# A change to a kernel

A Trainium2 kernel in Tile. Each change is traced through the code before it is run; then its result is given, and at the end why.

## The inputs

From the reference program:

~~~python
D_MODEL = 1024
BATCH = 1
SEQ = 512
DEPTH = 1
HEAD_DIM = 64
ROPE_DIM = HEAD_DIM // 4
ROPE_THETA = 500000.0
Q_BLOCK = 128
A_HEADS = 8
A_KV_RANK = 256
A_TOPK_MAX = 256
IDX_HEADS = 8
IDX_DIM = 32
IDX_ROPE = IDX_DIM // 4
B_PATTERNS = ((128, 1), (512, 4), (2048, 16))
B_HEADS_PER_GROUP = 4
B_HEADS = B_HEADS_PER_GROUP * len(B_PATTERNS)
N_EXPERTS = 64
TOP_K = 8
N_GROUPS = 8
TOPK_GROUPS = 4
D_EXPERT = 256
D_SHARED = 256
ROUTED_SCALE = 2.5
MOE_BLOCK = 128
ALPHA = (2.0 * DEPTH) ** 0.25
BETA = (8.0 * DEPTH) ** -0.25
LN_EPS = 1e-5
RMS_EPS = 1e-6
IN_SIZES = (A_HEADS * HEAD_DIM, A_KV_RANK, ROPE_DIM, IDX_HEADS * IDX_DIM, IDX_DIM, IDX_HEADS,
            B_HEADS * HEAD_DIM, B_HEADS * HEAD_DIM, B_HEADS * HEAD_DIM, D_MODEL, D_MODEL)
IN_TOTAL = sum(IN_SIZES)
V_COL_BLOCK = 8
kernel_name = 'hybrid_dsa_dilated_moe_deepnorm'
~~~

The reference program's inputs, by name, type and shape:

~~~text
x: float32 [1, 512, 1024]
positions: int32 [1, 512]
w_in: float32 [1, 1024, 5432]
b_gate: float32 [1, 2048]
g_kv: float32 [1, 256]
w_uk: float32 [1, 256, 8, 48]
w_uv: float32 [1, 256, 8, 64]
w_branch_a: float32 [1, 512, 1024]
w_branch_b: float32 [1, 256, 1024]
w_o: float32 [1, 1024, 1024]
ln1_g: float32 [1, 1024]
ln1_b: float32 [1, 1024]
w_router: float32 [1, 1024, 64]
router_bias: float32 [1, 64]
w1_e: float32 [1, 64, 1024, 256]
w3_e: float32 [1, 64, 1024, 256]
w2_e: float32 [1, 64, 256, 1024]
ws1: float32 [1, 1024, 256]
ws3: float32 [1, 1024, 256]
ws2: float32 [1, 256, 1024]
ln2_g: float32 [1, 1024]
ln2_b: float32 [1, 1024]
~~~

## The kernel

This version passes the check below. Parts that the changes do not touch are left out, as marked.

~~~python
import math
from contextlib import ExitStack
import numpy as np
import concourse.bass as bass
import concourse.tile as tile
from concourse import mybir
F32 = mybir.dt.float32
F32R = mybir.dt.float32r
BF16 = mybir.dt.bfloat16
I32 = mybir.dt.int32
AF = mybir.ActivationFunctionType
OP = mybir.AluOpType
AX = mybir.AxisListType
PSUM = bass.MemoryType.PSUM
DRAM = bass.MemoryType.DRAM
S, D = 512, 1024
NE = 64
N_STAT = 4
N_SOLO = 2
N_TILE = N_STAT + N_SOLO + (NE - N_STAT - N_SOLO) // 2
ALPHA = 2.0 ** 0.25
NEG = -1.0e30
FILL = -3.0e38
REPL = -3.4e38
MAGIC = 12582912.0
TWO_PI = 6.283185307179586
# ... lines 27 to 29 left out
PI_LIM = 3.1415925
_C = {}
# ... lines 32 to 36 left out
NCST = _n
NCST1 = _C["ident"][0]
def const_pack():
# ... lines 40 to 42 left out
    def put(k, v):
        c[:, _C[k][0]:_C[k][1]] = v
# ... lines 45 to 62 left out
    put("rq", np.where((np.arange(128) // 64)[None, :] == (np.arange(128) // 64)[:, None], np.tile(rq, 2)[None], -7.0))
# ... lines 64 to 73 left out
    def kp(w):
        k = w.shape[0] // 128
        return np.ascontiguousarray(w.reshape(k, 128, -1).transpose(1, 0, 2))
# ... lines 77 to 115 left out
def hybrid_layer_kernel(tc, xT, xn, pos, w_idx, w_blk, w_uk, w_uv, w_ab, w_o, w_r, w_s13, w_s2, w_e, ln, b_gate,
# ... lines 117 to 119 left out
    V, A, T, G = nc.vector, nc.scalar, nc.tensor, nc.gpsimd
    mm = T.matmul
    cpool = es.enter_context(tc.tile_pool(name="cpool", bufs=1))
    pages = es.enter_context(tc.tile_pool(name="pages", bufs=16))
    spp = es.enter_context(tc.tile_pool(name="spp", bufs=3))
    xtp = es.enter_context(tc.tile_pool(name="xtp", bufs=2))
    w4 = es.enter_context(tc.tile_pool(name="w4", bufs=2))
    w2 = es.enter_context(tc.tile_pool(name="w2", bufs=7))
    sm = es.enter_context(tc.tile_pool(name="sm", bufs=2))
    ppj = es.enter_context(tc.tile_pool(name="ppj", bufs=4, space=PSUM))
    pss = es.enter_context(tc.tile_pool(name="pss", bufs=2, space=PSUM))
    pst = es.enter_context(tc.tile_pool(name="pst", bufs=1, space=PSUM))
    pso = es.enter_context(tc.tile_pool(name="pso", bufs=1, space=PSUM))
    dpool = es.enter_context(tc.tile_pool(name="dpool", bufs=1, space=DRAM))
    def page(shape, dt=F32, name="pg"):
        return pages.tile([128] + shape, dt, name=name, tag="g")
    def page_x(shape, dt=F32, name="px"):
        return xtp.tile([128] + shape, dt, name=name, tag="x")
    def t4(shape, dt=F32, name="t4"):
        return w4.tile([128] + shape, dt, name=name, tag="a")
    def t2(shape, dt=F32, name="t2"):
        return w2.tile([128] + shape, dt, name=name, tag="a")
    def small(shape, name, dt=F32, bufs=2):
        return sm.tile([128] + shape, dt, name=name, tag=name, bufs=bufs)
    def pj(name="pj"):
        return ppj.tile([128, 512], F32, name=name, tag="pj")
    def ps_s(name="ps_s"):
        return pss.tile([128, 512], F32, name=name, tag="s")
    def ps_t(dt=F32, n=512, name="ps_t"):
        return pst.tile([128, n], dt, name=name, tag="t")
    def ps_o(name="ps_o"):
        return pso.tile([128, 512], F32, name=name, tag="o")
    def weave(a, na, b, nb):
        acc = 0.0
        for _ in a:
            acc += nb / na
            while acc >= 1.0:
                acc -= 1.0
                next(b, None)
    def drain(g):
        for _ in g:
            pass
    xh = [page([4, 512], F32R, name=f"xh{i}") for i in range(2)]
    xl = [page([4, 512], F32R, name=f"xl{i}") for i in range(2)]
    def split_to(hi, lo, raw, eng=None):
        A.copy(hi, raw)
        (eng or V).tensor_tensor(lo, raw, hi, op=OP.subtract)
# ... lines 167 to 169 left out
    def load_x(i):
        xr = page([4, 512], name="xr")
        for q in range(4):
            nc.sync.dma_start(xr[:, q], xT[:, 4 * i + q])
            split_to(xh[i][:, q], xl[i][:, q], xr[:, q])
            yield
    c_all = cpool.tile([128, NCST - NCST1], F32, name="c_all")
# ... lines 177 to 179 left out
    tok_b = cpool.tile([128, 4, 2], BF16, name="tok_b")
    pos_i = cpool.tile([128, 8], I32, name="pos_i")
    bgh = cpool.tile([128, 16], F32, name="bgh")
    gkv = cpool.tile([128, 2], F32, name="gkv")
    rb = cpool.tile([128, NE], F32, name="rb")
    def C(k):
        a, b = _C[k]
        return c_t1[:, a:b] if b <= NCST1 else c_all[:, a - NCST1:b - NCST1]
    ident = C("ident")
    identr = cpool.tile([128, 128], F32R, name="identr")
    identb = cpool.tile([128, 128], BF16, name="identb")
    ut_b = cpool.tile([128, 128], BF16, name="ut_b")
    ones_b = cpool.tile([128, 128], BF16, name="ones_b")
# ... lines 193 to 204 left out
        V.tensor_scalar(bgh, bgh, 0.5, None, op0=OP.mult)
    sp_tags = [("sp", 3)]
    def work_tile(shape, dt, name):
        tag, bufs = sp_tags[0]
        sp_tags.append(sp_tags.pop(0))
        return spp.tile([128] + shape, dt, name=name, tag=tag, bufs=bufs)
    def parts(sp, a):
        return [sp[:, i].rearrange("p (a b) -> p a b", a=a) for i in range(2)]
    def split(raw, n, name="sp", eng=None, own=False):
        sp = page([2, n], F32R, name=name) if own else work_tile([2, n], F32R, name)
        hi, lo = parts(sp, raw.shape[1])
        split_to(hi, lo, raw, eng)
        return hi, lo
    feed, fed, ready = [], [0, 0, 0], []
    SPLITS, LOADS = 2, 4
# ... lines 220 to 222 left out
            def load(k=k, n=n, raw=[]):
                if not raw:
                    for _ in range(n if xload is not None else 0):
                        next(xload, None)
                    raw.append(page([n, N], name="raw"))
                    nc.sync.dma_start(raw[0], src[:, k:k + n])
                return raw[0]
# ... lines 230 to 251 left out
    def sub():
        if subs:
            lo, raw, hi = subs.pop(0)
            V.tensor_tensor(lo, raw, hi, op=OP.subtract)
    def x_nat(part, kt, c):
        return part[kt // 4][:, kt % 4, c * 128:(c + 1) * 128]
    def x_perm(part, kt, c):
        return part[kt // 4][:, kt % 4, c::4]
    def mm3(o_, ah, al, bh, bl, start, stop):
        mm(o_, lhsT=ah, rhs=bh, start=start, stop=False)
        mm(o_, lhsT=ah, rhs=bl, start=False, stop=False)
        mm(o_, lhsT=al, rhs=bh, start=False, stop=stop)
    late = []
    def flush():
        if late:
            next(late.pop(0), None)
# ... lines 268 to 290 left out
    def proj_tok(N, xsel, done):
        def prod(p_, kt, hi, lo, c):
            mm3(p_, xsel(xh, kt, c), xsel(xl, kt, c), hi, lo, kt == 0, kt == 7)
        return block(N, prod, done)
    cs = cpool.tile([128, 2, 8, 8], F32, name="cs")
    csi = cpool.tile([128, 2, 4, 4], F32, name="csi")
# ... lines 297 to 311 left out
        V.tensor_tensor(ang, ang, kk, op=OP.add)
# ... lines 313 to 315 left out
    def rope(q, H, nf, cos, sin):
        x = q.rearrange("p h (a f) -> p h a f", a=2)
        sh = [128, H, 2, nf]
        n = H * 2 * nf
        tmp = t2([2, n], name="rope")
        ta, tb = [tmp[:, i].rearrange("p (h a f) -> p h a f", h=H, a=2) for i in range(2)]
        V.tensor_tensor(ta, x, cos.unsqueeze(1).unsqueeze(1).broadcast_to(sh), op=OP.mult)
        V.tensor_tensor(tb, x, sin.unsqueeze(1).unsqueeze(1).broadcast_to(sh), op=OP.mult)
        V.tensor_tensor(x[:, :, 0], ta[:, :, 0], tb[:, :, 1], op=OP.subtract)
        V.tensor_tensor(x[:, :, 1], ta[:, :, 1], tb[:, :, 0], op=OP.add)
    def rsqrt(v, n, name):
        i_ = small([n], name + "_i", I32)
        V.tensor_single_scalar(i_, v.bitcast(I32), 1, op=OP.arith_shift_right)
        V.tensor_scalar(i_, i_, -1.0, float(0x5f3759df), op0=OP.mult, op1=OP.add)
        r_ = i_.bitcast(F32)
        q_ = small([n], name + "_q")
        for it in range(3):
# ... lines 333 to 338 left out
        return r_
    def rsqrt1(v, name):
        i_ = small([1], name + "_i", I32)
        V.tensor_single_scalar(i_, v.bitcast(I32), 1, op=OP.arith_shift_right)
        V.tensor_scalar(i_, i_, -1.0, float(0x5f3759df), op0=OP.mult, op1=OP.add)
        r_ = i_.bitcast(F32)
        vh = small([1], name + "_v")
        V.tensor_scalar(vh, v, -0.5, None, op0=OP.mult)
        for it in range(3):
            q_ = small([1], name + f"_q{it}")
            V.scalar_tensor_tensor(q_, r_, vh, r_, op0=OP.mult, op1=OP.mult)
            n_ = small([1], name + f"_n{it}")
            V.scalar_tensor_tensor(n_, q_, 1.5, r_, op0=OP.add, op1=OP.mult)
            r_ = n_
        return r_
    iqT = [page_x([4, 512], F32R, name=f"iqT{i}") for i in range(2)]
    iw_sb = cpool.tile([128, 4, 8], F32, name="iw_sb")
    ixs = {}
    def idx_done(c, ps):
        ix = t2([312], name="ix")
        A.copy(ix, ps[:, :312])
        ixs[c] = ix
    def idx_post():
        for c in range(4):
# ... lines 363 to 381 left out
            for h2 in range(2):
                pt = ps_t(F32R) if h2 else pso.tile([128, 512], F32R, name="ps_o", tag="o")
# ... lines 384 to 388 left out
            pt = pso.tile([128, 512], F32R, name="ps_o", tag="o")
# ... lines 390 to 415 left out
    def topk():
        for c in (1, 2, 3):
            acc = selb[c]
            for _ in range(16):
                m8 = small([8], "m8")
                V.max(out=m8, in_=acc)
                V.match_replace(out=acc, in_to_replace=m8, in_values=acc, imm_value=REPL)
                yield
            V.tensor_scalar(acc, acc, -3.2e38, NEG, op0=OP.is_gt, op1=OP.mult)
            chosen.add(c)
# ... lines 426 to 429 left out
    def ckv_done(c, ps):
        A.copy(ckr[:, c], ps[:, 0:256])
        A.copy(bv0[:, c], ps[:, 256:512])
        junk = t2([256], name="junk")
        V.tensor_tensor_reduce(out=junk, in0=ckr[:, c], in1=ckr[:, c], scale=1.0, scalar=0.0, op0=OP.mult,
                               op1=OP.add, accum_out=ssq[:, c:c + 1])
# ... lines 436 to 441 left out
        for _ in range(7):
# ... lines 443 to 451 left out
        def f(c, ps):
            qt = t2([8, 64], name="qt")
            A.copy(qt.rearrange("p h d -> p (h d)"), ps)
            yield
            rope(qt[:, :, 0:16], 8, 8, cs[:, 0, off + c], cs[:, 1, off + c])
            yield
            pt = ps_t()
            for j in range(4):
                T.transpose(pt[:, j * 128:(j + 1) * 128], qt[:, 2 * j:2 * j + 2].rearrange("p h d -> p (h d)"),
                            ident)
            A.copy(dst[:, :, c * 128:(c + 1) * 128], pt.rearrange("p (j q) -> p j q", j=4))
            yield
# ... lines 464 to 466 left out
    def uk_pieces():
        def load(uraw=[]):
            if not uraw:
                uraw.append(page([2, 2, 512], name="uraw"))
                nc.sync.dma_start(uraw[0][:, 0], w_uk)
                nc.sync.dma_start(uraw[0][:, 1], w_uv)
            return uraw[0]
        feed.extend((load, i, 1024, 0) for i in range(2))
    def ukuv():
        _, uh, ul = take()
# ... lines 477 to 484 left out
        _, uh, ul = take()
# ... lines 486 to 495 left out
    def gates(b):
        g_ = page([4, 512], name="gt")
        gt.append(g_)
        def prod(p_, kt, hi, lo, q):
            qs = slice(q * 128, (q + 1) * 128)
            mm3(p_, hi[:, qs], lo[:, qs], xh[kt // 4][:, kt % 4], xl[kt // 4][:, kt % 4], kt == 0, kt == 7)
        def done(q, p_):
            d = 2 * b + q % 2 + (8 if q >= 2 else 0)
            A.activation(g_[:, q], p_, AF.Tanh, scale=0.5, bias=bgh[:, d:d + 1])
        return block(512, prod, done)
    def along(b, n=1):
        for _ in range(n):
            next(b, None)
    def softmax_rows(ps, n, bias, mx, den, aw):
        nms = []
        for hh in range(2):
            V.tensor_tensor_reduce(out=aw[:, hh, :n], in0=ps[hh][:, :n], in1=bias, scale=1.0, scalar=-3.4e38, op0=OP.add,
                                   op1=OP.max, accum_out=mx[hh])
            nms.append(small([1], "nm", bufs=4))
            V.tensor_scalar(nms[hh], mx[hh], -0.125, None, op0=OP.mult)
        for hh in range(2):
            A.activation(aw[:, hh, :n], aw[:, hh, :n], AF.Exp, scale=0.125, bias=nms[hh], accum_out=den[hh])
# ... lines 518 to 534 left out
    def rows_of(aw, hh, n):
        return aw[:, 2, hh * n:(hh + 1) * n] if n <= 256 else aw[:, 2 + hh, :n]
    def att_tile():
        return spp.tile([128, 4, 512], F32, name="aw", tag="aw", bufs=2)
# ... lines 539 to 553 left out
    HALF = [slice(0, 64), slice(64, 128)]
    aoT = [None, None]
    def sparse_jobs():
        aoT[:] = [page([4, 512], F32R, name=f"aoT{i}") for i in range(2)]
        po = {}
        def job(c, j):
# ... lines 560 to 571 left out
            for hh in range(2):
                L = aw[:, hh, :n]
# ... lines 574 to 590 left out
    st0 = cpool.tile([128, 4, 2, 4], F32, name="st0")
    st1 = cpool.tile([128, 4, 2, 4], F32, name="st1")
    stn = cpool.tile([128, 4, 2, 4], F32, name="stn")
    boT = [None]
    ods = []
    def dilated_jobs(grp):
# ... lines 597 to 601 left out
        def job(c, j):
# ... lines 603 to 636 left out
            if j == 1:
                A.copy(od[:, grp, :, cc], po[c][:, :256].rearrange("p (j q) -> p j q", j=2))
        return [job(c, j) for c in range(4) for j in range(2)]
    def dilated_join():
        od = ods[0]
        std = dpool.tile([S, 8], F32, name="std")
        nc.sync.dma_start(std.rearrange("(i r) f -> i r f", r=4), st1.rearrange("p r a h -> p r (a h)"))
        nc.sync.dma_start(stn.rearrange("p c a h -> p c (a h)"), std.rearrange("(c p) f -> p c f", p=128))
        mj = small([4, 4], "mj", bufs=1)
        V.tensor_tensor(mj, st0[:, :, 0], stn[:, :, 0], op=OP.max)
        wgt = small([2, 4, 4], "wgt", bufs=1)
        V.tensor_tensor(wgt[:, 0], st0[:, :, 0], mj, op=OP.subtract)
        V.tensor_tensor(wgt[:, 1], stn[:, :, 0], mj, op=OP.subtract)
        A.activation(wgt, wgt, AF.Exp, scale=0.125)
        dj = small([2, 4, 4], "dj", bufs=1)
        V.tensor_tensor(dj[:, 0], wgt[:, 0], st0[:, :, 1], op=OP.mult)
# ... lines 653 to 658 left out
        for j in range(2):
            pw = []
            for g in range(2):
                p_ = ps_s()
                for c in range(4):
                    wx = t2([2, 64], name="wx")
                    V.tensor_copy(wx, wgt[:, g, c, 2 * j:2 * j + 2].unsqueeze(2).broadcast_to([128, 2, 64]))
                    T.transpose(p_[:, c * 128:(c + 1) * 128], wx.rearrange("p a b -> p (a b)"), ident)
                pw.append(p_)
            bo = t2([512], name="bo")
            V.tensor_tensor(bo, od[:, 0, j], pw[0], op=OP.mult)
            bo1 = t2([512], name="bo1")
            V.tensor_tensor(bo1.rearrange("p (i r) -> p i r", r=4), od[:, 1, j].rearrange("p (r i) -> p i r", r=4),
                            pw[1].rearrange("p (i r) -> p i r", r=4), op=OP.mult)
# ... lines 673 to 676 left out
    def ab_load(b):
        raw = page([6, 256], name="rab")
        nc.sync.dma_start(raw, w_ab[b])
        lo_ = t4([2, 512], F32R, name="spb")
        hb, lb = [lo_[:, i].rearrange("p (a b) -> p a b", a=2) for i in range(2)]
        ha = split(raw[:, 0:4], 1024, "spa")
        split_to(hb, lb, raw[:, 4:6])
        return ha, (hb, lb)
    def branches(b, sab):
        g_ = gt[b]
        hl = sab[b]
        for d in range(2):
            ds_ = slice(d * 128, (d + 1) * 128)
            pa, pb = ps_s(), (ps_t() if d == 0 else ps_o())
            for k in range(4):
                mm3(pa, hl[0][0][:, k, ds_], hl[0][1][:, k, ds_], aoT[0][:, k], aoT[1][:, k], k == 0, k == 3)
            yield
            for k in range(2):
                mm3(pb, hl[1][0][:, k, ds_], hl[1][1][:, k, ds_], boT[0][:, 0, k], boT[0][:, 1, k], k == 0, k == 1)
            if d == 0 and b < 3:
                sab.append(ab_load(b + 1))
            ga, gb = g_[:, d], g_[:, 2 + d]
            V.scalar_tensor_tensor(ga, ga, 1.0, pa, op0=OP.add, op1=OP.mult)
# ... lines 700 to 702 left out
            for t in range(2):
                tt = slice(256 * t, 256 * t + 256)
                A.activation(mh[t][:, kd], ga[:, tt], AF.Copy, scale=0.5)
                V.scalar_tensor_tensor(ml[t][:, kd], ga[:, tt], 0.5, mh[t][:, kd], op0=OP.mult, op1=OP.subtract)
            yield
    def expert_load(q, eid=None, eng=()):
        src = w_e[q:q + 1] if eid is None else w_e[bass.ds(nc.sync.value_load(eid[0:1, bass.ds(q, 1)], min_val=0,
                                                                             max_val=NE - 1), 1)]
        r = []
        for i in range(3):
            t_ = page([2048], name="we")
            (G if i in eng else nc.sync).dma_start(t_, src[:, :, i * 2048:(i + 1) * 2048].rearrange("a p f -> p (a f)"))
            r.append(t_)
        return r
    def xl_all():
        yield from load_x(0)
        yield from load_x(1)
        load_consts()
        yield
        rope_tables()
    xld = xl_all()
    pieces(w_idx, 312, (1, 1, 2, 2, 2), xld)
    for j in (0, 5, None, 1, 2, 3, 4, 6, 7, 8, 9):
        if j is None:
            uk_pieces()
        else:
            pieces(w_blk[j], 512)
    with tc.manual_schedule(engines={mybir.EngineType.SP}):
        drain(proj_tok(312, x_nat, idx_done))
        drain(xld)
    def fill():
        yield from proj_tok(512, x_nat, ckv_done)
# ... lines 735 to 743 left out
        bv12 = dst["bv12"] = page([4, 512], name="bv12")
        yield from proj_tok(512, x_perm, lambda c, ps: A.copy(bv12[:, c], ps))
        for b in range(4):
            yield from gates(b)
    with tc.manual_schedule(engines={mybir.EngineType.PE, mybir.EngineType.DVE}):
        f_ = fill()
        ip, cn, sc_, tk = idx_post(), ckv_norm(), scores(), topk()
        for n in range(16):
            next(f_)
            if n >= 4:
                along(ip)
        drain(ip)
        for n in range(16):
            next(f_)
            along(cn)
            if n >= 1:
                along(sc_)
        drain(cn)
        for n in range(34):
            next(f_)
            along(sc_)
            if n == 10:
                drain(sc_)
            if n > 10:
                along(tk)
        bursts(dilated_jobs(0), f_, lambda job: 2, tk)
        sj = sparse_jobs()
        bursts(sj, f_, lambda job: 3 if job in sj[12:] else 2, tk)
    with tc.manual_schedule(engines={mybir.EngineType.PE}):
        bursts(dilated_jobs(1), f_, lambda job: 2)
        dj_ = dilated_join()
        next(dj_)
        for _ in range(12):
            next(f_, None)
        for _ in range(2):
            next(dj_)
            for _ in range(2):
                next(f_, None)
        mh[:] = [page([8, 256], F32R, name=f"mh{i}") for i in range(2)]
        ml[:] = [page([8, 256], F32R, name=f"ml{i}") for i in range(2)]
        sab = [ab_load(0)]
        drain(f_)
        sp_tags[:] = [("sp", 3), ("aw", 2), ("sp", 3), ("aw", 2), ("sp", 3)]
        for b in range(4):
            drain(branches(b, sab))
    def ln_bcast(i, name, eng=None):
        t_ = page([2, D], name=name)
        (eng or nc.scalar).dma_start(t_, bass.AP(tensor=ln.tensor, offset=ln.offset + 2 * i * D, ap=[[0, 128], [1, 2 * D]]))
        return t_
    def layer_norm(z, gb, o_, name):
        bs = small([2, 6], name + "_bs")
        for i in range(2):
            V.bn_stats(bs[:, i], z[:, i * 512:(i + 1) * 512])
        mv = small([2], name + "_mv")
        V.bn_aggr(mv, bs)
        ve = small([1], name + "_ve")
        V.tensor_scalar(ve, mv[:, 1:2], 1e-5, None, op0=OP.add)
        r_ = rsqrt1(ve, name)
        V.scalar_tensor_tensor(z, z, mv[:, 0:1], gb[:, 0], op0=OP.subtract, op1=OP.mult)
        V.scalar_tensor_tensor(o_, z, r_, gb[:, 1], op0=OP.mult, op1=OP.add)
    wts = {}
    ln1 = ln_bcast(0, "ln1")
    h_sb = [page_x([2, D], name=f"h{i}") for i in range(2)]
    hT = []
    s13, s2 = [], []
    wr_sb = t2([8, NE], name="wr_sb")
    nc.scalar.dma_start(wr_sb, w_r)
    pos1 = cpool.tile([128, 4, N_TILE], F32, name="pos1")
    pos0 = cpool.tile([128, 4, N_STAT], F32, name="pos0")
    hD = dpool.tile([S, D], F32, name="hD")
    accD = dpool.tile([S, D], F32, name="accD")
    HQ = 1
    HV = 1
    YG = 0
    hz = [h_sb[1 - c // 2][:, c % 2] for c in range(4)]
    OST = (1,2,5,8)
    GA = 2
    FL = (4,2,1,5,0,2,1)
    wo_sp = []
    def wo_pieces():
        for half in range(2):
            for k in (0, 4):
                raw = page([4, 512], name="raw")
                nc.sync.dma_start(raw, w_o[half][:, k:k + 4])
                for j in (0, 2):
                    yield half, k + j, split(raw[:, j:j + 2], 1024, "wo", own=len(wo_sp) >= 5)
    def wo_tile(c):
        ct = slice(c % 2 * 128, c % 2 * 128 + 128)
        ps = [pj() for _ in range(2)]
        src = wo_pieces() if c == 0 else iter(wo_sp)
        for half, k, (hi, lo) in src:
            if c == 0:
                wo_sp.append((half, k, (hi, lo)))
            if k == 0:
                hs = slice(half * 512, (half + 1) * 512)
                xt_ = t2([512], name="xt_")
                nc.scalar.dma_start(xt_, xn[:, c, hs])
            for r in range(2):
# ... lines 842 to 847 left out
    xsel = cpool.tile([128, 4, 4, NE], BF16, name="xsel")
    def route(c):
        cc = slice(c * 128, (c + 1) * 128)
        pl = ps_s()
        for kt in range(8):
            mm(pl[:, :NE], lhsT=hT[c // 2][:, c % 2, kt], rhs=wr_sb[:, kt], start=(kt == 0), stop=(kt == 7))
        yield
        rt = t2([4, NE], name="rt")
        s_, bi, wr_ = rt[:, 0], rt[:, 1], rt[:, 2]
        A.activation(s_, pl[:, :NE], AF.Tanh, scale=0.5)
        V.tensor_scalar(s_, s_, 0.5, 0.5, op0=OP.mult, op1=OP.add)
        V.tensor_tensor(bi, s_, rb, op=OP.add)
# ... lines 860 to 866 left out
        V.max(out=top, in_=gs)
        V.memset(top[:, 4:8], -REPL)
        rk = small([8], "rk")
        V.match_replace(out=rk, in_to_replace=top, in_values=gs, imm_value=REPL)
        V.tensor_scalar(rk, rk, -3.2e38, NEG, op0=OP.is_gt, op1=OP.mult)
        V.tensor_tensor(bg, bg, rk.unsqueeze(2).broadcast_to([128, 8, 8]), op=OP.add)
        e8 = small([8], "e8")
        V.max(out=e8, in_=bi)
        V.match_replace(out=bi, in_to_replace=e8, in_values=bi, imm_value=REPL)
# ... lines 876 to 879 left out
        V.tensor_reduce(ws, s_, axis=AX.X, op=OP.add)
        V.reciprocal(ws, ws)
        V.tensor_scalar(s_, s_, ws, 2.5, op0=OP.mult, op1=OP.mult)
        V.tensor_copy(xsel[:, c, 1], s_)
        V.tensor_tensor(wr_, s_, xsel[:, c, 1], op=OP.subtract)
        V.tensor_copy(xsel[:, c, 2], wr_)
        V.tensor_tensor(wr_, wr_, xsel[:, c, 2], op=OP.subtract)
        V.tensor_copy(xsel[:, c, 3], wr_)
    def h_rows(c):
        layer_norm(hz[c], ln1, hz[c], "ln1")
        (nc.scalar if HQ else nc.sync).dma_start(hD[c * 128:(c + 1) * 128], hz[c])
        yield
        if c % 2 == 0:
            hT.append(page([2, 8, 128], name=f"hT{c // 2}"))
        for q in range(2):
            pt = ps_t() if q == 0 else ps_o()
            for k in range(4):
                kk_ = 4 * q + k
                T.transpose(pt[:, k * 128:(k + 1) * 128], hz[c][:, kk_ * 128:(kk_ + 1) * 128], ident)
            dst_ = hT[c // 2][:, c % 2, 4 * q:4 * q + 4].rearrange("p k t -> p (k t)")
            if q and c == 3 and HV:
                V.tensor_copy(dst_, pt)
            else:
                A.copy(dst_, pt)
        yield
        ro = route(c)
        yield next(ro)
        ya = t4([D], name="ya")
        if YG:
            G.tensor_scalar(ya, hz[c], ALPHA, None, op0=OP.mult)
        else:
            A.activation(ya, hz[c], AF.Copy, scale=ALPHA)
        nc.scalar.dma_start(accD[c * 128:(c + 1) * 128], ya)
        yield from ro
    def places(dst_, selx, n):
        pp = ps_o()
        for c in range(4):
            for c2 in range(c + 1):
                mm(pp[:, c * n:(c + 1) * n], lhsT=(ut_b if c2 == c else ones_b), rhs=selx[:, c2], start=(c2 == 0),
                   stop=(c2 == c))
        V.tensor_tensor(dst_, pp[:, :4 * n].rearrange("p (c e) -> p c e", c=4), selx, op=OP.mult)
    tws = cpool.tile([128, 4, N_STAT, 3], BF16, name="tws")
    def one_hot(pos_, i):
        oh = t2([4, 128], BF16, name="oh")
        V.tensor_tensor(oh, C("iota1").unsqueeze(1).broadcast_to([128, 4, 128]),
                        pos_[:, :, i].unsqueeze(2).broadcast_to([128, 4, 128]), op=OP.is_equal)
        return oh
    def slot_mm(oh, qs, tw_):
        pl = ps_o()
        if qs is None or tw_ is not None:
            for c in range(4):
                mm(pl[:, 0:2], lhsT=oh[:, c], rhs=tok_b[:, c], start=(c == 0), stop=(c == 3))
        if tw_ is not None:
            for c in range(4):
                mm(pl[:, 2:2 + 3 * len(qs)], lhsT=oh[:, c],
                   rhs=tw_[:, c, qs[0]:qs[0] + len(qs)].rearrange("p q a -> p (q a)"), start=(c == 0), stop=(c == 3))
        return pl
    def slot_rows(pl):
        lo_ = small([1], "li", bufs=4)
        V.tensor_scalar(lo_, pl[:, 1:2], 512.0, None, op0=OP.add)
        ii = small([1], "ii", I32, bufs=8)
        V.tensor_tensor(ii, pl[:, 0:1], lo_, op=OP.add)
        return ii
    def slot_weights(pl, n):
        wv = small([2], "wv", bufs=8)
        V.tensor_reduce(wv[:, :n], pl[:, 2:2 + 3 * n].rearrange("p (q a) -> p q a", a=3), axis=AX.X, op=OP.add)
        return wv
    def tile_list(oh, qs, tw_):
        pl = slot_mm(oh, qs, tw_)
        return [slot_rows(pl), slot_weights(pl, len(qs))]
    tiles = [[q] for q in range(N_STAT + N_SOLO)]
    tiles += [[q, q + 1] for q in range(N_STAT + N_SOLO, NE, 2)]
    lists = {}
    Pm = cpool.tile([128, 128], BF16, name="Pm")
    eid = cpool.tile([1, NE], I32, name="eid")
    tw = cpool.tile([128, 4, NE, 3], BF16, name="tw")
    selq = cpool.tile([128, 4, NE], BF16, name="selq")
    selt = cpool.tile([128, 4, N_TILE], BF16, name="selt")
    def order():
        seld = t2([4, 2, NE], BF16, name="seld")
        V.tensor_copy(seld, xsel[:, :, 0].unsqueeze(2).broadcast_to([128, 4, 2, NE]))
        pc = ps_o()
        for c in range(4):
            mm(pc[:, 0:NE], lhsT=ones_b, rhs=xsel[:, c, 0], start=(c == 0), stop=(c == 3))
        for c in range(4):
            mm(pc[:, NE:NE + 2], lhsT=seld[:, c].rearrange("p a e -> p (a e)"), rhs=ones_b[:, 0:2], start=(c == 0),
               stop=(c == 3))
        cn = small([NE + 2], "cn", bufs=1)
        A.copy(cn, pc[:, 0:NE + 2])
        V.memset(cn[:, 0:N_STAT], -1.0)
        own = cn[:, NE:NE + 1]
        b1 = small([NE], "b1", bufs=1)
        V.scalar_tensor_tensor(b1, cn[:, 0:NE], own, C("lte"), op0=OP.is_equal, op1=OP.mult)
        V.scalar_tensor_tensor(b1, cn[:, 0:NE], own, b1, op0=OP.is_gt, op1=OP.add)
        rk = small([1], "rke", bufs=1)
        V.tensor_reduce(rk, b1, axis=AX.X, op=OP.add)
        sc = C("stat")
        V.tensor_scalar(rk, rk, sc[:, 0:1], sc[:, 1:2], op0=OP.mult, op1=OP.add)
        V.tensor_scalar(Pm, C("rq"), rk, None, op0=OP.is_equal)
        ecol = small([1], "ecol", BF16, bufs=1)
        V.tensor_copy(ecol, sc[:, 2:3])
        yield
        pe = ps_o()
        mm(pe[0:1, 0:NE], lhsT=ecol[0:NE], rhs=Pm[0:NE, 0:NE], start=True, stop=True)
        V.tensor_copy(eid, pe[0:1, 0:NE])
        pt = ps_t(BF16, 1024)
        for c in range(4):
            for a in range(2):
                T.transpose(pt[:, (2 * c + a) * 128:(2 * c + a + 1) * 128],
                            xsel[:, c, 2 * a:2 * a + 2].rearrange("p a e -> p (a e)"), identb)
        xT_ = t2([1024], BF16, name="xselT")
        A.copy(xT_, pt)
        yield
        for a in range(2):
            pq = pj()
            for c in range(4):
                mm(pq[:, c * 128:(c + 1) * 128], lhsT=xT_[:, (2 * c + a) * 128:(2 * c + a + 1) * 128], rhs=Pm,
                   start=True, stop=True)
            pv = pq.rearrange("p (c b e) -> p c b e", c=4, b=2)
            if a == 0:
                A.copy(selq, pv[:, :, 0])
                V.tensor_copy(tw[:, :, :, 0], pv[:, :, 1])
            else:
                V.tensor_copy(tw[:, :, :, 1], pv[:, :, 0])
                A.copy(tw[:, :, :, 2], pv[:, :, 1])
        q0 = N_STAT + N_SOLO
        V.tensor_copy(selt[:, :, :q0], selq[:, :, :q0])
# ... lines 1007 to 1010 left out
    nbi = cpool.tile([1, NE + 1], I32, name="nbi")
    def spill():
        q0 = N_STAT + N_SOLO
        pc = ps_o()
        for c in range(4):
            mm(pc[0:1, 0:N_TILE], lhsT=ones_b[:, 0:1], rhs=selt[:, c], start=(c == 0), stop=(c == 3))
        nt = t2([3, N_TILE], name="nt")[0:1]
        for b in range(3):
            V.tensor_scalar(nt[:, b], pc[0:1, 0:N_TILE], 128.5 + 128.0 * b, None, op0=OP.is_gt)
# ... lines 1020 to 1023 left out
        V.tensor_copy(nbi[:, q0 + 1:NE:2], nt[:, 0, q0:])
        nm_ = t2([1], name="nmx")[0:1]
        V.tensor_reduce(nm_, nt[:, 0], axis=AX.X, op=OP.max)
        V.tensor_copy(nbi[:, NE:NE + 1], nm_)
    xgs, xts = {}, {}
    def gather_rows(ii, xg):
        G.indirect_dma_start(out=xg, out_offset=None, in_=hD[:, :],
                             in_offset=bass.IndirectOffsetOnAxis(ap=ii[:, 0:1], axis=0),
                             bounds_check=S - 1, oob_is_err=False)
        return xg
    def gather(i):
        xgs[i] = gather_rows(lists[i][0], xg2[i // 2 % (GA - 1)][:, i % 2])
    def xpose_to(xt, xg, q):
        pt = ps_t()
        for k in range(4):
            kk_ = 4 * q + k
            T.transpose(pt[:, k * 128:(k + 1) * 128], xg[:, kk_ * 128:(kk_ + 1) * 128], ident)
        split_to(xt[:, 0, 4 * q:4 * q + 4], xt[:, 1, 4 * q:4 * q + 4], pt.rearrange("p (k t) -> p k t", k=4))
    def xpose(i, q):
        if q == 0:
            xts[i] = page_x([2, 8, 128], F32R, name="xt")
        xpose_to(xts[i], xgs[i], q)
    def act_si(ph, w_):
        si = t2([256], name="si")
        A.activation(si, ph[:, 0:256], AF.Silu)
        V.scalar_tensor_tensor(si, si, w_, ph[:, 256:512], op0=OP.mult, op1=OP.mult)
        return si
    def act_t(si):
        pt = ps_o()
        for f in range(2):
            T.transpose(pt[:, f * 128:(f + 1) * 128], si[:, f * 128:(f + 1) * 128], ident)
        at = t2([2, 2, 128], F32R, name="at")
        split_to(at[:, 0], at[:, 1], pt[:, :256].rearrange("p (f t) -> p f t", f=2))
        return at
    def finish(ii, py, last=False):
        y = t4([D], name="y")
        for n in range(2):
            if n and last:
                V.tensor_copy(y[:, n * 512:(n + 1) * 512], py[n])
            else:
                A.copy(y[:, n * 512:(n + 1) * 512], py[n])
        G.indirect_dma_start(out=accD[:, :], out_offset=bass.IndirectOffsetOnAxis(ap=ii[:, 0:1], axis=0),
                             in_=y, in_offset=None, compute_op=OP.add, bounds_check=S - 1, oob_is_err=False)
    sh_si = {}
    def shared(c):
        cc = slice(c * 128, (c + 1) * 128)
        p_ = pj()
        for kt in range(8):
            mm(p_, lhsT=hT[c // 2][:, c % 2, kt], rhs=s13[kt // 4][:, kt % 4], start=(kt == 0), stop=(kt == 7))
            yield
        si = t2([256], name="si")
        A.activation(si, p_[:, :256], AF.Silu)
        V.tensor_tensor(si, si, p_[:, 256:], op=OP.mult)
        sh_si[c] = si
    def shared_out(c):
        pt = ps_o()
        for f in range(2):
            T.transpose(pt[:, f * 128:(f + 1) * 128], sh_si[c][:, f * 128:(f + 1) * 128], ident)
        at = t2([2, 128], name="ats")
        A.copy(at, pt[:, :256].rearrange("p (f t) -> p f t", f=2))
        yield
        y = t4([D], name="ys")
        for n in range(2):
            py = pj()
            for f in range(2):
                mm(py, lhsT=at[:, f], rhs=s2[0][:, f, n * 512:(n + 1) * 512], start=(f == 0), stop=(f == 1))
                yield
            A.copy(y[:, n * 512:(n + 1) * 512], py)
        G.dma_start(accD[c * 128:(c + 1) * 128], y, accum_op=OP.add)
    def shared_all():
        yield from shared(0)
        yield from shared(1)
        yield from shared_out(0)
        yield from shared(2)
        yield from shared_out(1)
        yield from shared(3)
        yield from shared_out(2)
        yield
        yield from shared_out(3)
    sh_rest = shared_all()
    def fill_sh(n):
        for _ in range(n):
            next(sh_rest, None)
    LOOK = 2
    SHE = 2
    OHP = 1
    AHEAD = 4
    def prefetch(q):
        if q < NE and q not in wts:
            wts[q] = expert_load(q, None if q < N_STAT else eid)
    WL = ((),(0,),(),(1,),())
    EG = (0,1,2)
    PL = 5
    tile_of = {q: i for i, tl in enumerate(tiles) for q in tl}
    steps = []
    TE = 0
    for q in range(NE + 1):
        if q == NE - 1 and TE:
            steps += [(q - 1, 4), (q - 1, 5)] + [(q, p_) for p_ in range(4)]
            continue
        for p_ in range(4):
            if q < NE:
                steps.append((q, p_))
            if q > 0 and p_ in (2, 3):
                steps.append((q - 1, 2 + p_))
    pieces, lpend = {}, []
    todo = iter(steps)
    def split_next(eng=None):
        st_ = next(todo, None)
        if st_ is None:
            return
        q, p_ = st_
        if p_ == 0 and eng is None:
            for j in range(q + AHEAD + 1):
                prefetch(j)
        wp = wts[q][p_ // 2].rearrange("p (k n) -> p k n", k=4)
        pieces[st_] = split(wp[:, 2 * (p_ % 2):2 * (p_ % 2) + 2], 1024, eng=eng)
    A.activation(small([1], "warm", bufs=1), ident[:, 0:1], AF.Silu)
    with tc.manual_schedule(engines={mybir.EngineType.PE, mybir.EngineType.SP, mybir.EngineType.Pool}):
        ch = [h_rows(c) for c in range(4)]
        for c in range(4):
            for n, _ in enumerate(wo_tile(c)):
                if c and n in (0, 7):
                    next(ch[c - 1], None)
                elif c > 1 and n in (1, 2, 3):
                    next(ch[c - 2], None)
            for j in WL[c]:
                wts[j] = expert_load(j)
            if c == 0:
                for i in range(2):
                    s13.append(page([4, 512], name=f"s13{i}"))
                    nc.sync.dma_start(s13[i], w_s13[:, 4 * i:4 * i + 4])
                s2.append(page([2, D], name="s2"))
                nc.sync.dma_start(s2[0], w_s2)
        for j in WL[4]:
            wts[j] = expert_load(j)
        xg2 = [page([2, D], name=f"xg{i}") for i in range(GA - 1)]
        for _ in range(PL):
            split_next(G)
        next(ch[3])
        fill_sh(4)
        drain(ch[2])
        for x_ in xg2:
            G.memset(x_, 0.0)
        for n in FL[:3]:
            fill_sh(n)
            next(ch[3])
        fill_sh(FL[3])
        places(pos0, xsel[:, :, 0, 0:N_STAT], N_STAT)
        ohs = [one_hot(pos0, 0)]
        fill_sh(FL[4])
        for i in range(2):
            if i:
                ohs.append(one_hot(pos0, 1))
            lists[i] = [slot_rows(slot_mm(ohs[i], None, None))]
            gather(i)
        if 2 not in wts:
            wts[2] = expert_load(2, None, EG)
        drain(ch[3])
        for j in range(3):
            V.tensor_copy(tws[:, :, :, j], xsel[:, :, 1 + j, 0:N_STAT])
        ohs.append(one_hot(pos0, 2))
        fill_sh(FL[5])
        lists[2] = tile_list(ohs[2], tiles[2], tws)
        xpose(0, 0)
        fill_sh(1)
        xpose(0, 1)
        gather(2)
        ohs.append(one_hot(pos0, 3))
        od_ = order()
        next(od_)
        lists[3] = tile_list(ohs[3], tiles[3], tws)
        fill_sh(FL[6])
    for q in range(AHEAD):
        prefetch(q)
    LG = (1,)
    dummies, ln2 = [], []
    phs, sis, ats, pys = {}, {}, {}, {}
    with tc.manual_schedule():
        for n, (q, p_) in enumerate(steps):
            i = tile_of[q]
            first, last = q == tiles[i][0], q == tiles[i][-1]
            if n in OST:
                next(od_, None)
            if n in (2, 3):
                lists[n - 2] += tile_list(ohs[n - 2], tiles[n - 2], tws)[1:]
            if lpend and p_ == 3:
                j, oh = lpend.pop()
                lists[j] = tile_list(oh, tiles[j], tw)
            if p_ == 0 and first and n and i + GA < len(tiles):
                gather(i + GA)
            j = i + GA + 1
            if first and p_ == 1 + OHP and N_STAT <= j < len(tiles):
                lpend.append((j, one_hot(pos1, j)))
            if n == max(OST) + 1:
                spill()
            if i and n % SHE == 0 and next(sh_rest, 1) == 1 and not ln2:
                ln2.append(ln_bcast(1, "ln2", nc.sync))
                for i_ in range(5):
                    dummies.append(page([2048], name=f"dum{i_}"))
                    nc.sync.dma_start(dummies[-1][:, :8], pos.bitcast(F32))
            if p_ == 4 and q == NE - 2 and TE:
                sis[q] = act_si(phs.pop(q), lists[i][1][:, q - tiles[i][0]:][:, 0:1])
                ats[q] = act_t(sis.pop(q))
            if p_ == 0 and q > 0 and q - 1 in phs:
                sis[q - 1] = act_si(phs.pop(q - 1), lists[tile_of[q - 1]][1][:, q - 1 - tiles[tile_of[q - 1]][0]:][:, 0:1])
            while len(pieces) <= LOOK and len(pieces) < len(steps) - n:
                split_next()
            hi, lo = pieces.pop((q, p_))
            if p_ < 4:
                if p_ == 0:
                    phs[q] = ps_s()
                for r in range(2):
                    k = 2 * p_ + r
                    mm3(phs[q], xts[i][:, 0, k], xts[i][:, 1, k], hi[:, r], lo[:, r], k == 0, k == 7)
            else:
                f = p_ - 4
                if first and f == 0:
                    pys[i] = [pj(), pj()]
                for n_ in range(2):
                    mm3(pys[i][n_], ats[q][:, 0, f], ats[q][:, 1, f], hi[:, n_], lo[:, n_], first and f == 0,
                        last and f == 1)
                if last and f == 1:
                    finish(lists[i][0], pys.pop(i), n == len(steps) - 1)
            if p_ == 1 and q - 1 in sis:
                ats[q - 1] = act_t(sis.pop(q - 1))
            if p_ == 1 and last and i + 1 < len(tiles):
                xpose(i + 1, 0)
            if p_ == 4 and q + 2 < NE and q + 1 == tiles[tile_of[q + 1]][-1]:
                xpose(tile_of[q + 1] + 1, 1)
            if q == 0 and p_ == 2:
                xpose(1, 1)
            if q == NE - 1 and p_ == 3:
                sis[q] = act_si(phs.pop(q), lists[i][1][:, q - tiles[i][0]:][:, 0:1])
                ats[q] = act_t(sis.pop(q))
            if n == len(steps) - 4:
                for d_ in dummies:
                    G.memset(d_[:, :8], 0.0)
    def overflow():
        q0 = N_STAT + N_SOLO
        with tc.If(nc.values_load(nbi[0:1, NE:NE + 1], min_val=0, max_val=3) > 0):
            posq = t2([4, NE], name="posq")
            V.tensor_copy(posq[:, :, :q0], pos1[:, :, :q0])
            V.tensor_copy(posq[:, :, q0::2], pos1[:, :, q0:])
            V.tensor_copy(posq[:, :, q0 + 1::2], pos1[:, :, q0:])
            with tc.For_i(0, NE, 1) as q:
                with tc.If(nc.values_load(nbi[0:1, bass.ds(q, 1)], min_val=0, max_val=3) > 0):
                    w_ = expert_load(q, eid)
                    pc, wc = t2([4, 1], name="pc"), t2([4, 1, 3], BF16, name="wc")
                    V.tensor_copy(pc, posq[:, :, bass.ds(q, 1)])
                    V.tensor_copy(wc, tw[:, :, bass.ds(q, 1)])
                    for b in range(1, 4):
                        pb = t2([4, 1], name="pb")
                        V.tensor_scalar(pb, pc, -128.0 * b, None, op0=OP.add)
                        ii, wv = tile_list(one_hot(pb, 0), [0], wc)
                        xg = page([D], name="xgo")
                        G.memset(xg, 0.0)
                        gather_rows(ii, xg)
                        xt = page_x([2, 8, 128], F32R, name="xt")
                        xpose_to(xt, xg, 0)
                        xpose_to(xt, xg, 1)
                        ph = ps_s()
                        for p_ in range(4):
                            hi, lo = split(w_[p_ // 2].rearrange("p (k n) -> p k n", k=4)[:, 2 * (p_ % 2):][:, :2], 1024)
                            for r in range(2):
                                k = 2 * p_ + r
                                mm3(ph, xt[:, 0, k], xt[:, 1, k], hi[:, r], lo[:, r], k == 0, k == 7)
                        at = act_t(act_si(ph, wv[:, 0:1]))
                        py = [pj(), pj()]
                        for f in range(2):
                            hi, lo = split(w_[2].rearrange("p (k n) -> p k n", k=4)[:, 2 * f:2 * f + 2], 1024)
                            for n_ in range(2):
                                mm3(py[n_], at[:, 0, f], at[:, 1, f], hi[:, n_], lo[:, n_], f == 0, f == 1)
                        finish(ii, py)
    overflow()
    zs = [page([D], name="z") for _ in range(4)]
    mv = small([4, 2], "mv2", bufs=1)
    for c in range(4):
        nc.sync.dma_start(zs[c], accD[c * 128:(c + 1) * 128])
    rs = []
    for c in range(4):
        bs = small([2, 6], "bs2", bufs=4)
        for i in range(2):
            V.bn_stats(bs[:, i], zs[c][:, i * 512:(i + 1) * 512])
        V.bn_aggr(mv[:, c], bs)
        V.scalar_tensor_tensor(zs[c], zs[c], mv[:, c, 0:1], ln2[0][:, 0], op0=OP.subtract, op1=OP.mult)
        ve = small([1], "ve2", bufs=4)
        V.tensor_scalar(ve, mv[:, c, 1:2], 1e-5, None, op0=OP.add)
        r_ = rsqrt1(ve, ("ln1", "ln2")[c % 2])
        if c in LG:
            A.activation(zs[c], zs[c], AF.Copy, scale=r_)
            G.tensor_tensor(zs[c], zs[c], ln2[0][:, 1], op=OP.add)
        else:
            V.scalar_tensor_tensor(zs[c], zs[c], r_, ln2[0][:, 1], op0=OP.mult, op1=OP.add)
        nc.sync.dma_start(out[c * 128:(c + 1) * 128], zs[c])
    es.close()
_ORDER = ["xT", "xn", "pos", "w_idx", "w_blk", "w_uk", "w_uv", "w_ab", "w_o", "w_r", "w_s13", "w_s2", "w_e", "ln",
          "b_gate", "g_kv", "rbias", "cst"]
def kernel(**inputs):
    import concourse.bacc as _bacc
    from concourse.bass_utils import run_bass_kernel_spmd as _run
    nc = _bacc.Bacc("TRN2", target_bir_lowering=False, num_devices=1, dynamic_dma_scratch_size=2048)
    packed = pack_inputs(inputs)
    arrays, args = {}, []
    for name in _ORDER:
        a = np.ascontiguousarray(packed[name])
        arrays[f"in_{name}_dram"] = a
        args.append(nc.dram_tensor(f"in_{name}_dram", a.shape, mybir.dt.from_np(a.dtype), kind="ExternalInput").ap())
    args.append(nc.dram_tensor("out_0_dram", (S, D), F32, kind="ExternalOutput").ap())
    with tile.TileContext(nc) as tc:
        hybrid_layer_kernel(tc, *args)
    r = _run(nc, [arrays], core_ids=[0])
    return r.results[0]["out_0_dram"].reshape(1, S, D)
~~~

## The check

Each version is built for the chip and then run in the instruction-level simulator with its race detector on. The run must end, and the outputs must be finite and agree with the reference within bounds. A version can fail by a data race, a semaphore race, a deadlock, NaN or inf, wrong values, a read of memory that it has not written, or a refusal by the build. The simulator fills memory that was never written with NaN and refuses most reads of bytes that still belong to an earlier tile. Tile gives a tile its slot at its first write; tiles of one tag take their slots in the order in which the code first writes them, while other ready work may be reordered; a deadlock over slots is found when the kernel is built.

## Change 1, to the kernel above

~~~diff
--- before.py
+++ after.py
@@ -934,11 +934,13 @@
                 mm(pl[:, 2:2 + 3 * len(qs)], lhsT=oh[:, c],
                    rhs=tw_[:, c, qs[0]:qs[0] + len(qs)].rearrange("p q a -> p (q a)"), start=(c == 0), stop=(c == 3))
         return pl
+    rowf, last_rows = [], []
     def slot_rows(pl):
         lo_ = small([1], "li", bufs=4)
         V.tensor_scalar(lo_, pl[:, 1:2], 512.0, None, op0=OP.add)
         ii = small([1], "ii", I32, bufs=8)
         V.tensor_tensor(ii, pl[:, 0:1], lo_, op=OP.add)
+        rowf[:] = [(pl, lo_)]
         return ii
     def slot_weights(pl, n):
         wv = small([2], "wv", bufs=8)
@@ -1199,8 +1201,9 @@
     LG = (1,)
     dummies, ln2 = [], []
     phs, sis, ats, pys = {}, {}, {}, {}
-    with tc.manual_schedule():
-        for n, (q, p_) in enumerate(steps):
+    CUT = steps.index((tiles[-2][-1], 5)) + 1
+    def routed(n0, n1):
+        for n, (q, p_) in list(enumerate(steps))[n0:n1]:
             i = tile_of[q]
             first, last = q == tiles[i][0], q == tiles[i][-1]
             if n in OST:
@@ -1210,6 +1213,10 @@
             if lpend and p_ == 3:
                 j, oh = lpend.pop()
                 lists[j] = tile_list(oh, tiles[j], tw)
+                if j == len(tiles) - 1:
+                    rf = small([1], "rowf", bufs=1)
+                    V.tensor_tensor(rf, rowf[0][0][:, 0:1], rowf[0][1], op=OP.add)
+                    last_rows.append(rf)
             if p_ == 0 and first and n and i + GA < len(tiles):
                 gather(i + GA)
             j = i + GA + 1
@@ -1243,8 +1250,8 @@
                 for n_ in range(2):
                     mm3(pys[i][n_], ats[q][:, 0, f], ats[q][:, 1, f], hi[:, n_], lo[:, n_], first and f == 0,
                         last and f == 1)
-                if last and f == 1:
-                    finish(lists[i][0], pys.pop(i), n == len(steps) - 1)
+                if last and f == 1 and i < len(tiles) - 1:
+                    finish(lists[i][0], pys.pop(i))
             if p_ == 1 and q - 1 in sis:
                 ats[q - 1] = act_t(sis.pop(q - 1))
             if p_ == 1 and last and i + 1 < len(tiles):
@@ -1256,9 +1263,11 @@
             if q == NE - 1 and p_ == 3:
                 sis[q] = act_si(phs.pop(q), lists[i][1][:, q - tiles[i][0]:][:, 0:1])
                 ats[q] = act_t(sis.pop(q))
-            if n == len(steps) - 4:
+            if n == CUT - 1:
                 for d_ in dummies:
                     G.memset(d_[:, :8], 0.0)
+    with tc.manual_schedule():
+        routed(0, CUT)
     def overflow():
         q0 = N_STAT + N_SOLO
         with tc.If(nc.values_load(nbi[0:1, NE:NE + 1], min_val=0, max_val=3) > 0):
@@ -1297,25 +1306,76 @@
                         finish(ii, py)
     overflow()
     zs = [page([D], name="z") for _ in range(4)]
-    mv = small([4, 2], "mv2", bufs=1)
-    for c in range(4):
-        nc.sync.dma_start(zs[c], accD[c * 128:(c + 1) * 128])
-    rs = []
-    for c in range(4):
-        bs = small([2, 6], "bs2", bufs=4)
-        for i in range(2):
-            V.bn_stats(bs[:, i], zs[c][:, i * 512:(i + 1) * 512])
-        V.bn_aggr(mv[:, c], bs)
-        V.scalar_tensor_tensor(zs[c], zs[c], mv[:, c, 0:1], ln2[0][:, 0], op0=OP.subtract, op1=OP.mult)
-        ve = small([1], "ve2", bufs=4)
-        V.tensor_scalar(ve, mv[:, c, 1:2], 1e-5, None, op0=OP.add)
-        r_ = rsqrt1(ve, ("ln1", "ln2")[c % 2])
-        if c in LG:
-            A.activation(zs[c], zs[c], AF.Copy, scale=r_)
-            G.tensor_tensor(zs[c], zs[c], ln2[0][:, 1], op=OP.add)
-        else:
+    with tc.manual_schedule():
+        for c in range(4):
+            nc.sync.dma_start(zs[c], accD[c * 128:(c + 1) * 128])
+        routed(CUT, len(steps))
+        back = t2([4, 128], name="back")
+        for c in range(4):
+            V.tensor_scalar(back[:, c], C("iota1"), last_rows[0], 1.0 - 128.0 * c, op0=OP.subtract, op1=OP.is_equal)
+        y = t4([D], name="y")
+        py = pys.pop(len(tiles) - 1)
+        A.copy(y[:, :512], py[0])
+        V.tensor_copy(y[:, 512:], py[1])
+        zp = {}
+        def sums(c):
+            zp[c] = [(ps_s if c == 1 else pj)() for _ in range(2)]
+            for n_ in range(2):
+                mm(zp[c][n_], lhsT=ident, rhs=zs[c][:, n_ * 512:(n_ + 1) * 512], start=True, stop=False)
+            for n_ in range(2):
+                mm(zp[c][n_], lhsT=back[:, c], rhs=y[:, n_ * 512:(n_ + 1) * 512], start=False, stop=True)
+        mvs, chains = {}, {}
+        def stats(c):
+            bs = small([2, 6], "bs2")
+            for i in range(2):
+                V.bn_stats(bs[:, i], zp[c][i])
+                yield
+            mvs[c] = small([2], "mv2")
+            V.bn_aggr(mvs[c], bs)
+            yield
+        def rs_chain(c):
+            ve = small([1], "ve2")
+            V.tensor_scalar(ve, mvs[c][:, 1:2], 1e-5, None, op0=OP.add)
+            yield
+            i_ = small([1], "rs_i", I32)
+            V.tensor_single_scalar(i_, ve.bitcast(I32), 1, op=OP.arith_shift_right)
+            vh = small([1], "rs_v")
+            V.tensor_scalar(vh, ve, -0.5, None, op0=OP.mult)
+            yield
+            V.tensor_scalar(i_, i_, -1.0, float(0x5f3759df), op0=OP.mult, op1=OP.add)
+            yield
+            r_ = i_.bitcast(F32)
+            for it in range(3):
+                q_ = small([1], f"rs_q{it}")
+                V.scalar_tensor_tensor(q_, r_, vh, r_, op0=OP.mult, op1=OP.mult)
+                yield
+                n_ = small([1], f"rs_n{it}")
+                V.scalar_tensor_tensor(n_, q_, 1.5, r_, op0=OP.add, op1=OP.mult)
+                r_ = n_
+                yield r_
+        def centre(c):
+            for i in range(2):
+                h_ = slice(i * 512, (i + 1) * 512)
+                V.scalar_tensor_tensor(zs[c][:, h_], zp[c][i], mvs[c][:, 0:1], ln2[0][:, 0, h_], op0=OP.subtract,
+                                       op1=OP.mult)
+                yield
+        for c in range(3):
+            sums(c)
+        drain(stats(0))
+        for c in range(4):
+            ch_ = rs_chain(c)
+            for _ in range(2):
+                next(ch_)
+            for k, _ in enumerate(centre(c)):
+                r_ = next(ch_)
+            if c == 0:
+                sums(3)
+            for _ in (stats(c + 1) if c < 3 else ()):
+                r_ = next(ch_)
+            for r_ in ch_:
+                pass
             V.scalar_tensor_tensor(zs[c], zs[c], r_, ln2[0][:, 1], op0=OP.mult, op1=OP.add)
-        nc.sync.dma_start(out[c * 128:(c + 1) * 128], zs[c])
+            nc.sync.dma_start(out[c * 128:(c + 1) * 128], zs[c])
     es.close()
 _ORDER = ["xT", "xn", "pos", "w_idx", "w_blk", "w_uk", "w_uv", "w_ab", "w_o", "w_r", "w_s13", "w_s2", "w_e", "ln",
           "b_gate", "g_kv", "rbias", "cst"]
~~~

### Trace

1. The diff, hunk by hunk.
- `slot_rows` records `(pl, lo_)` in `rowf`. It touches the "o" PSUM bank and tag "li".
- The step loop becomes `routed(n0, n1)`, with `CUT` from `steps.index`.
- At list 34, `rf` (new tag "rowf", one buffer) is formed from `pl` and `lo_`.
- `finish` is skipped for the last tile.
- The dummy memsets move to `n == CUT - 1`. `routed(0, CUT)` runs before `overflow()`, the rest after it.
- The tail loads `zs`, runs the last steps, and builds `back` (t2) and `y` (t4). It sums in PSUM (`pj`, `ps_s`), takes statistics from PSUM, and normalises with interleaved generators. New small tags are `rs_*`; `mv2`, `bs2` and `ve2` change.

2. What is `CUT`? There are 6 single tiles and 29 pairs, so `tiles[-2]` is [60, 61]. For q=62 the steps are (62,0), (62,1), (62,2), (61,4), (62,3), (61,5). There are 64·4+64·2 = 384 steps. Eight remain: (63,0), (63,1), (63,2), (62,4), (63,3), (62,5), (63,4), (63,5). So `CUT` is 376, and (61,5) has finished tile 33 before it. `routed` has no yield, so calling it executes it. Its assigned names are local, and the shared objects are only mutated.

3. Which tiles are live across `overflow()`? `phs[62]` completed at (62,3) and is unread until (63,0): one of two "s" slots. `xts[34]` was filled by `xpose(34,0)` at (61,1) and `xpose(34,1)` at (60,4): one of two "x" slots. Two split pieces, (63,0) and (63,1), are live. `pys[34]` does not exist until (62,4), and no "o" or "t" tile is pending.

4. Can overflow get slots with those held? It writes `ph = ps_s()` three times, with one free slot reused after `act_si`. This works if slots come from a free pool and fails under strict rotation. `wr_sb` settles it: it is a t2 tile read by every `route(c)` while far more than seven t2 tiles come and go, which strict rotation could not serve. `xt` likewise reuses the slot of `xts[33]`, last read at (61,3).

5. Split tags cycle sp, aw, sp, aw, sp, with 3 sp and 2 aw slots. Two adjacent held pieces are sp+aw, aw+sp or sp+sp, so overflow always has one of each free. Overflow takes 6·3 = 18 tags. Piece 378 therefore has cycle index a+2+18, equal to a modulo 5, the same tag as piece 376. The held sets after that are (a, a+1, a), (a+1, a, a+1), (a, a+1, a+2). No set holds three aw, and three sp at most. Every release precedes its claim in code order, so no slot cycle arises.

6. Pages, 16 slots: at the cut `w63[1]`, `w63[2]`, `w62[2]` and `ln2` are needed. The five dummies end at step 375. Overflow wants three weights plus `xgo`; `zs` wants four afterwards. There is ample room, and no prefetch beyond expert 63 remains.

7. Is `rf` right and written before its read? List 34 is pushed when i=31 at p_=2 and popped at p_=3, well before 376. `tile_list` calls `slot_rows` once, so `rowf[0]` is that list's pair. The add reads one PSUM operand and one SBUF operand, legal on VectorE, and precedes the next `ps_o()`. Overflow rewrites `rowf` but not `last_rows`.

8. The index: `iota1 - rf == 1 - 128c` gives rf = iota1 - 1 + 128c. `one_hot` compares iota1 with inclusive counts from `ut_b`, zero where unselected, so it appears to be 1..128; its filling line is left out. Column m then matches token 128c+m. The row value is the one `ii` carries. The +512 and `bounds_check=S - 1` imply 512 for an empty slot, which needs iota1 = 129 at c=3 and more for smaller c. No column matches. Small integers are exact in fp32.

9. Could an empty slot bring NaN into the sum? Zero times NaN would. `xg2` is memset to 0 and later holds gathered rows of `hD`, so those rows stay finite, and `act_si` multiplies by a weight sum of zero. `y` is wholly written: the ScalarE half from `py[0]`, the VectorE half from `py[1]`, in different banks.

10. Does the final row sum contain everything? Tiles 0..33 and the shared rows accumulate into `accD`, and overflow adds before the `zs` loads in code; Tile orders those through `accD`. Tile 34 reaches the result only through `back`. Each listed token has one slot, and positions above 128 go to overflow. Nothing is added twice.

11. PSUM in the tail: `pys[34]` holds two pj slots and `sums(0)` takes the other two. `sums(1)` takes both "s" slots after `act_si` read `phs[62]` and `phs[63]`. `sums(2)` takes the slots of `pys[34]`, freed by the `y` copies. `sums(3)` follows `centre(0)`, the last reader of `zp[0]`. Each group starts with `start=True` in its own bank, 512 fp32 wide, and the identity and `back` products are fp32 on both sides. The PSUM rule in the Trainium skill on two open groups clearing each other's bits is not met: one group per bank.

12. `bn_stats` reads a PSUM bank of 512. `centre` has one PSUM tensor, an SBUF scalar and `ln2`; it writes `zs[c]` after PE read it in `sums(c)`, a dependency Tile tracks. For c=3 `sums(3)` precedes `centre(3)`.

13. Generator counts: `rs_chain` yields 3+6 = 9 times. Two are taken first and two in `centre` (the integer step, q0). For c<3, three go with `stats` (n0, q1, n1), and the final loop takes q2 and n2. For c=3 the final loop takes five and also ends on n2. So `r_` is the third iterate, never None. `mvs[2]` is made during c=1, after `centre(0)` read `mvs[0]`; two buffers suffice. The same holds for `bs2` and each `rs_*` tag.

14. In-order queues in the second manual block: SP loads `zs`, then stores outputs. PE runs the steps, then the sums. Every wait points backwards in code, so the engines cannot close a cycle. `back` (2 KiB) and `y` (4 KiB) fit existing slot sizes. The new small tags replace others of like size; the full SBUF total cannot be formed because lines are left out.

15. Weighing: no fault follows from the printed lines. The riskiest new access is the read of `phs[62]` after the conditional block, where overflow also claims tag "s". It closes because the read at (63,0), `act_si(phs.pop(q - 1), ...)`, keeps that slot unreleased while overflow's `ph` uses the other. Remaining doubt is SBUF space and live tiles crossing the control flow. The forecast is a pass.

Verdict before the run: it passes the check (chance of passing: 80 in 100).

### Result

The version deadlocked.

~~~text
DeadlockException: Deadlock detected!
Tile xt_11008 (needed by I-10933, BassTileConditionalBlock from kernel.py::1273) is waiting for a slot of tag 'x' of pool 'xtp' (bufs=2); only 1 of that tag's slots is held (by xt_10790), but this control-flow block can't start until as many are free as its body uses.
If the tiles on a line above must be live at the same time, raise bufs= for their tag or give some of them another tag.
  line 1393, in kernel: with tile.TileContext(nc) as tc:
~~~

## Trying a fix

The conditional block at line 1273 cannot start: its body takes `xt` once per `b`, three times, and counts on both slots of tag 'x', but `xt_10790` holds one. Only `xts[34]` is live there: filled before the cut at 376, read from (62,0) until (63,3). Running `overflow()` after `routed(0, CUT)` set this off. Step 4 assumed one reusable slot would do, but the block reserves slots before starting.

Two more tags have the same slip. `ph = ps_s()` occurs three times while `phs[62]` holds one of two "s" slots. Eighteen splits cycle through three "sp" and two "aw" slots while pieces 376 and 377 hold two.

A repair can fit the body beside `xts[34]` and `phs[62]`, which are live at the cut, and hold no piece over it. Thus one `xt` and one `ph` serve all three `b`; look-ahead stops at `n1`.

~~~diff
--- before.py
+++ after.py
@@ -1235,5 +1235,5 @@
             if p_ == 0 and q > 0 and q - 1 in phs:
                 sis[q - 1] = act_si(phs.pop(q - 1), lists[tile_of[q - 1]][1][:, q - 1 - tiles[tile_of[q - 1]][0]:][:, 0:1])
-            while len(pieces) <= LOOK and len(pieces) < len(steps) - n:
+            while len(pieces) <= LOOK and len(pieces) < n1 - n:
                 split_next()
             hi, lo = pieces.pop((q, p_))
@@ -1282,4 +1282,6 @@
                     V.tensor_copy(pc, posq[:, :, bass.ds(q, 1)])
                     V.tensor_copy(wc, tw[:, :, bass.ds(q, 1)])
+                    xt = page_x([2, 8, 128], F32R, name="xt")
+                    ph = ps_s()
                     for b in range(1, 4):
                         pb = t2([4, 1], name="pb")
@@ -1289,8 +1291,6 @@
                         G.memset(xg, 0.0)
                         gather_rows(ii, xg)
-                        xt = page_x([2, 8, 128], F32R, name="xt")
                         xpose_to(xt, xg, 0)
                         xpose_to(xt, xg, 1)
-                        ph = ps_s()
                         for p_ in range(4):
                             hi, lo = split(w_[p_ // 2].rearrange("p (k n) -> p k n", k=4)[:, 2 * (p_ % 2):][:, :2], 1024)
~~~

The block now needs one "x" and one "s" slot, which are free, and every "sp" and "aw" slot is released before it. Rewriting `xt` and `ph` waits for their earlier readers. Keeping `w63[0]` makes five live pages; the body's six bring eleven of 16. No "pj", "o", "t" or t4 tile crosses the cut. The remaining risk is a fault in the tail that the deadlock hid; its small tags replace others of like size. A pass is likely. Chance of passing: 80 in 100.

The patched version passed the check.

The deadlock is gone and the reference still matches, in a version not run on a chip. The patch cures the fault for the check and keeps the change's order: `overflow()` still precedes the last steps. It gives up splitting pieces 376 and 377 before the block, and alternating `xt` and `ph` buffers between `b` rounds. No run tested the `ph` or look-ahead hunk alone.

## Why change 1 failed

The rule that decides the case stands in the message: a control-flow block starts only once the slots that its body uses are free, because Tile schedules an `If` as one discrete unit. Here the readers placed after it cannot release the slot of `xts[34]` for it: they write `phs[63]`, whose first write in tag "s" comes behind the body's `ph`. Before the change every step ran before `overflow()`, so no routed tile of these tags had a reader behind the block.

On a chip. The build stops while the instructions are being ordered, so no program exists and nothing reaches a chip.

The trace in hindsight. Step 4 went wrong: "This works if slots come from a free pool". It assumed that a block takes slots tile by tile, as straight code does. `wr_sb` shows only that free slots need not rotate; it says nothing of a control-flow block. Step 4's "`xt` likewise reuses the slot of `xts[33]`" is the same error, on the tag that the message names. Steps 2 and 3 had already listed the steps left to run and the "x", "s" and split tiles live at the cut.

By the same rule step 5 was too weak: one free slot of each split tag does not show that the block can start. Its close, "Every release precedes its claim in code order", is false, since pieces 376 and 377 are read at (63,0) and (63,1), behind the block. The patched version lowers the body's need to one 'x' and one "s" slot and holds no split piece over the block, all at once, so no run shows whether "s" or the splits alone would have stopped it. Step 14 looked for a cycle only inside the second manual block, not between the conditional block and the steps behind it. Step 15 chose the right kind of crossing but closed it with step 4's assumption. Step 6 counted one `xgo` where the body writes three; six pages still fit.

To carry over. When a change moves work across a `tc.If` or `tc.For_i`, list every tile live across it by tag, and check, for each tag whose live tiles the body does not use, that the slots left free cover the tiles of that tag that the body writes, up to `bufs`, even where the body would need them only one after another. Count a slot whose last reader stands after the block as held, unless that reader can be ordered before the block.
